# A change to a kernel

A Trainium2 kernel in raw Bass. Each change is traced through the code before it is run; then its result is given, and at the end why.

## The inputs

From the reference program:

~~~python
D_MODEL = 1024
BATCH = 1
SEQ = 256
DEPTH = 2
N_A = DEPTH // 2
N_B = DEPTH - N_A
H_A = 16
NOPE_A = 64
ROPE_A = 32
V_A = 64
Q_LORA = 768
KV_LORA = 256
WIDTH_A = H_A * V_A
QBLOCK = 128
H_B = 16
HD_B = 64
WIDTH_B = H_B * HD_B
MOBA_BLOCK = 256
MOBA_TOPK = 3
QCHUNK = 8
THETA = 10000.0
LN_EPS = 1e-5
RMS_EPS = 1e-6
ALPHA = (2 * DEPTH) ** 0.25
BETA = (8 * DEPTH) ** (-0.25)
DEPTH_2 = 1
EPS = 1e-6
GRID_W = 64
D_MIX = D_MODEL
GLA_HEADS = 4
GLA_DK = 64
GLA_DV = 128
GLA_KEY_WIDTH = GLA_HEADS * GLA_DK
GLA_WIDTH = GLA_HEADS * GLA_DV
GLA_GATE_RANK = 16
GLA_GATE_NORM = 16.0
GLA_CHUNK = 64
ATT_HEADS = 8
ATT_KV_HEADS = 2
ATT_HEAD_DIM = 64
ATT_WIDTH = ATT_HEADS * ATT_HEAD_DIM
ATT_KV_WIDTH = ATT_KV_HEADS * ATT_HEAD_DIM
Q_BLOCK = 128
ROPE_THETA = 10000.0
N_GROUPS = 8
EXPERTS_PER_GROUP = 8
N_EXPERTS = N_GROUPS * EXPERTS_PER_GROUP
TOP_K = 2
D_EXPERT = 512
MOE_BLOCK = 128
D_IN = 2336
_drawn_inputs = setup_inputs
def setup_inputs(seed=0):
    out = dict(first_inputs(seed))
    for name, value in second_inputs(seed + 1).items():
        if name != "x":
            out[name + "_2"] = value
    return out
def setup_inputs(seed=0):
    import zlib
    import numpy as np
    out = dict(_drawn_inputs(seed))
    spreads = {}
    factors = {'mla_q_norm': 8.0,
     'mla_kv_norm': 8.0,
     'gla_up_fwd_bias_2': 3.324,
     'gla_up_bwd_bias_2': 2.951,
     'gla_out_gain_2': 6.815,
     'q_norm_gain_2': 3.028,
     'k_norm_gain_2': 4.171,
     'att_out_gain_2': 3.177,
     'norm2_gain_2': 2.891,
     'b_group_2': 6.954,
     'b_expert_2': 8.0,
     'final_gain_2': 2.834}
    for name, (base, spread) in spreads.items():
        noise = np.random.default_rng([zlib.crc32(name.encode()), seed]).standard_normal(out[name].shape)
        drawn = base * np.exp(spread * noise) if base else spread * noise
        out[name] = __import__('jax').numpy.asarray(drawn.astype(out[name].dtype))
    for name, factor in factors.items():
        out[name] = (out[name] * factor).astype(out[name].dtype)
    return out
~~~

## The kernel

This version passes the check below. Parts that the changes do not touch are left out, as marked.

~~~python
from contextlib import ExitStack
import numpy as np
import concourse.bass as bass
from concourse import mybir
ALU = mybir.AluOpType
ACT = mybir.ActivationFunctionType
AX = mybir.AxisListType
F32 = mybir.dt.float32
F32R = mybir.dt.float32r
BF16 = mybir.dt.bfloat16
I32 = mybir.dt.int32
P = 128
D = 1024
SEQ = 256
TILES = SEQ // P
KD = D // P
H = 16
NOPE, ROPE, VD = 64, 32, 64
QKD = NOPE + ROPE
Q_LORA, KV_LORA = 768, 256
HD = 64
SCALE_A = QKD ** -0.5
SCALE_B = HD ** -0.5
ALPHA = 4 ** 0.25
LN_EPS = 1e-5
RMS_EPS = 1e-6
GH, GDK, GDV = 4, 64, 128
GW = GH * GDK
CHUNK = 64
NCHUNK = SEQ // CHUNK
QH, KVH = 8, 2
NG, EPG = 8, 8
NE = NG * EPG
FE = 512
SLOTS = 32
GROUP = 4
ROUNDS = NE // GROUP
PASSES = SEQ // SLOTS
BIG = 1e30
RING = 6
SLOT = 4096
LAG = 2
BLOCKS = (
# ... lines 44 to 53 left out
JOBS = []
# ... lines 55 to 64 left out
JOB = {job: n for n, job in enumerate(JOBS)}
def block_of(job):
    name, b, _ = job
    first = min(i for i, x in enumerate(BLOCKS) if x[0] == name)
    return first if name == "mla_w_ukv" else first + b
LAST_JOB = [max(n for n, job in enumerate(JOBS) if block_of(job) == b) for b in range(len(BLOCKS))]
SPLIT = [n for n, block in enumerate(BLOCKS) if block[0] in ("mla_w_in", "moba_w_kv", "moba_w_in", "moba_w_o")]
OUT_B = next(b for b in SPLIT if BLOCKS[b][0] == "moba_w_o")
PAIR = {b: (b % 2 if BLOCKS[b][0] == "mla_w_in" else int(BLOCKS[b][0] == "moba_w_o" and BLOCKS[b][2] > 0))
        for b in SPLIT}
KV_ORDER = [(way, step) for step in range(SEQ // 64 - 1) for way in range(2)]
RSQRT = {}
# ... lines 77 to 81 left out
    RSQRT[_name] = (_n, _at, _w)
    _at += _w
RSQRT_COLS = _at
GAIN_Q, GAIN_N1, GAIN_MIX, GAIN_ROWS = 0, 8, 16, 24
def shape_constants():
    f = np.float32
    tok = np.arange(SEQ, dtype=f)
    def tiled(a):
        return a.reshape(TILES, P, -1).transpose(1, 0, 2).reshape(P, -1)
    def half_tables(dim):
        inv = f(10000.0) ** (-np.arange(0, dim, 2, dtype=f) / f(dim))
        ang = (tok[:, None] * inv[None, :]).astype(f)
        c, s = np.cos(ang), np.sin(ang)
        return tiled(np.concatenate([c, c], 1)), tiled(np.concatenate([-s, s], 1))
# ... lines 96 to 108 left out
    out = {
# ... lines 110 to 118 left out
        "iota": np.tile(np.arange(SLOTS), (P, 1)),
        "desc": np.tile(np.arange(NE, 0, -1), (P, 1)),
    }
    return {k: np.ascontiguousarray(v, dtype=f) for k, v in out.items()}
def const_layout():
    at, out = 0, {}
    for k, v in shape_constants().items():
        out[k] = (at, v.shape[1])
        at += v.shape[1]
    return out, at
def build(nc, t):
    where, const_cols = const_layout()
    with ExitStack() as ctx:
        def sb(name, shape, dt=F32):
            return ctx.enter_context(nc.sbuf_tensor(name, shape, dt))
        def sem(name):
            return ctx.enter_context(nc.semaphore(name))
        bank = [ctx.enter_context(nc.psum_tensor(f"bank{i}", [P, 512], F32)) for i in range(8)]
# ... lines 137 to 140 left out
        def shared(name, shape, at):
            return nc.alloc_sbuf_tensor_at(name, shape, F32R, offset=at)
        def aligned():
            return -(-nc.sbuf_base // 32) * 32
# ... lines 145 to 153 left out
        gate = sb("gate", [P, TILES, D])
        wide = sb("wide", [P, TILES, D])
# ... lines 156 to 163 left out
        tmp = sb("tmp", [P, 2, 1024])
# ... lines 165 to 171 left out
        rstd = sb("rstd", [P, RSQRT_COLS])
# ... lines 173 to 179 left out
        def const(name):
            a, n = where[name]
            return consts[:, a:a + n]
# ... lines 183 to 228 left out
        row_landed = sem("row_landed")
# ... lines 230 to 240 left out
        rsqrt_done = sem("rsqrt_done")
        sumsq_done = sem("sumsq_done")
        latents_normed = sem("latents_normed")
        heads_roped = sem("heads_roped")
        key_rope_placed = sem("key_rope_placed")
        scores_in_psum = sem("scores_in_psum")
        max_done = sem("max_done")
        probs_done = sem("probs_done")
        out_in_psum = sem("out_in_psum")
        out_drained = sem("out_drained")
        mixed_ready = sem("mixed_ready")
        hi_ready = sem("hi_ready")
        split_ready = sem("split_ready")
        hi_used = sem("hi_used")
        res_ready = sem("res_ready")
        ln_used = sem("ln_used")
        normed_ready = sem("normed_ready")
        gqa_ready = sem("gqa_ready")
        decay_in_psum = sem("decay_in_psum")
        decay_log = sem("decay_log")
        decay_ready = sem("decay_ready")
# ... lines 262 to 301 left out
        TR = {}
# ... lines 303 to 308 left out
        UNITS_A = UNITS_B = H * TILES
        UNITS_G = QH * TILES
        UNIT0 = {"a": 0, "b": UNITS_A, "g": UNITS_A + UNITS_B}
        OUT0 = {"a": 0, "b": 4, "g": 8}
        def state_of(way, step):
            n = 3 * way + step
            return state[:, n] if n < 4 else state_b[:, n - 4]
        def unit_of(u):
            group, tile, h = u // (8 * TILES), u // 8 % TILES, u % 8
            return 8 * group + h, tile
        def piece_of(b, piece):
            k, width = 2 * SPLIT.index(b) + piece, BLOCKS[b][3]
            at = slice(4 * width * piece, 4 * width * (piece + 1))
            return k, ring[:, b % RING, at], ring_lo[:, b % RING, at], pieces[PAIR[b]][piece][:, 0:4 * width]
        def after_block(b):
            n = SPLIT.index(b) + 1
            return SPLIT[n] if n < len(SPLIT) and SPLIT[n] == b + 1 else None
        def keys_of(kind, tile):
            return SEQ if kind == "g" else P * (tile + 1)
        @block.sync
        def _(sp):
            sp.dma_start(consts[:, 0:P], t["consts"][:, 0:P]).then_inc(ident_landed, 16)
            sp.dma_start(res[:], t["x"].rearrange("b (t p) d -> p (b t) d", p=P)).then_inc(x_landed, 16)
            for b, (name, kc, first, n) in enumerate(BLOCKS):
                slot = b % RING
                if b >= RING:
                    sp.wait_ge(proj_in_psum, LAST_JOB[b - RING] + 1)
                w = t[name]
                src = (w if name == "moba_w_kv" else w[0])[:, first:first + n].rearrange("(c p) n -> p c n", p=P)
                dst = ring[:, slot, 0:kc * n].rearrange("p (c n) -> p c n", c=kc)
                sp.dma_start(dst, src).then_inc(block_landed[slot], 16)
                if b == 1:
                    sp.dma_start(consts[:, P:], t["consts"][:, P:]).then_inc(consts_landed, 16)
            def load_expert(e, parity, waits):
                base = 3 * parity
                waits(0)
                for k, name in ((0, "w_gate_2"), (1, "w_up_2")):
                    src = t[name][0, bass.ds(e, 1)].rearrange("e (p c) f -> p (e c f)", c=KD)
                    sp.dma_start(ring[:, base + k, :], src).then_inc(gate_up_landed[parity], 16)
                waits(1)
                src = t["w_down_2"][0, bass.ds(e, 1)].rearrange("e (j p) n -> p (e j) n", p=P)
                sp.dma_start(ring[:, base + 2, :].rearrange("p (j n) -> p j n", j=4), src).then_inc(
                    down_landed[parity], 16)
            def front_done(parity):
                def waits(k):
                    slots = (3 * parity, 3 * parity + 1) if k == 0 else (3 * parity + 2,)
                    last = max(b for b in range(len(BLOCKS)) if b % RING in slots)
                    sp.wait_ge(proj_in_psum, LAST_JOB[last] + 1)
                return waits
            def expert_used(before):
                def waits(k):
                    sp.wait_ge(hidden_in_psum if k == 0 else down_in_psum, before)
                return waits
            for e in range(2):
                load_expert(e, e, front_done(e))
            with sp.Fori(0, ROUNDS - 1) as r:
                for i in range(GROUP):
                    load_expert(GROUP * r + (i + 2), i % 2, expert_used(GROUP * r + (i + 1)))
            for e in range(NE - 2, NE):
                load_expert(e, e % 2, expert_used(e - 1))
            sp.wait_ge(routing_ready, 1)
            most = sp.value_load(largest[0:1, 0:1], min_val=0, max_val=SEQ)
            with sp.If(most > SLOTS):
                with sp.Fori(1, PASSES) as p:
                    for e in range(2):
                        load_expert(e, e, expert_used(NE * p + (e - 1)))
                    with sp.Fori(0, ROUNDS - 1) as r:
                        for i in range(GROUP):
                            load_expert(GROUP * r + (i + 2), i % 2, expert_used(NE * p + GROUP * r + (i + 1)))
                    for e in range(NE - 2, NE):
                        load_expert(e, e % 2, expert_used(NE * p + (e - 1)))
            for tile in range(TILES):
                sp.wait_ge(out_ready, tile + 1)
                sp.dma_start(t["out"][0, tile * P:(tile + 1) * P, :], wide[:, tile, :]).then_inc(out_stored, 16)
            sp.wait_ge(out_stored, 16 * TILES)
        @block.gpsimd
        def _(pool):
            nc.gpsimd.memset(power[:], -0.5).then_inc(power_set, 1)
            pool.wait_ge(power_set, 1)
            for n, a, w in RSQRT.values():
                pool.wait_ge(rsqrt_asked, n + 1)
                nc.gpsimd.tensor_tensor(rstd[:, a:a + w], var[:, a:a + w], power[:, 0:w], ALU.pow).then_inc(
                    rsqrt_done, 1)
        @block.scalar
        def _(act):
            rows = ((GAIN_Q, t["mla_q_norm"], 6), (6, t["mla_kv_norm"], 2), (GAIN_N1, t["norm1_gain_2"], 8),
                    (GAIN_MIX, t["gla_out_gain_2"], 1), (GAIN_MIX + 1, t["gla_out_gain_2"], 1),
                    (GAIN_MIX + 2, t["gla_out_gain_2"], 1), (GAIN_MIX + 3, t["gla_out_gain_2"], 1),
                    (GAIN_MIX + 4, t["att_out_gain_2"], 4))
            for a, src, n in rows:
                act.dma_start(gain_rows[a:a + n, :], src[0].rearrange("(r p) -> r p", p=P)).then_inc(gains_landed, 16)
            def load_row(dst, src, signal):
                act.dma_start(dst, src.rearrange("(a n) -> a n", a=1).to_broadcast([P, src.shape[0]])).then_inc(
                    signal, 16)
            def load_ln(layer):
                load_row(ln_row[:, 0, :], t["ln_g"][layer], ln_landed)
                load_row(ln_row[:, 1, :], t["ln_b"][layer], ln_landed)
# ... lines 406 to 409 left out
            def start_job(job):
                act.wait_ge(proj_in_psum, JOB[job] + 1)
                return proj_bank[JOB[job] % 2]
            def squares(src, column, spare=tmp[:, 0, :]):
                return nc.scalar.activation(spare[:, 0:src.shape[-1]], src, ACT.Square,
                                            accum_out=small[:, column:column + 1])
            chain = [0]
            def link(ins):
                chain[0] += 1
                ins.then_inc(act_chain, 1)
                act.wait_ge(act_chain, chain[0])
            def split_hi(b, piece):
                k, w, _, hi = piece_of(b, piece)
                if piece == 0:
                    act.wait_ge(block_landed[b % RING], 16 * (b // RING + 1))
                before = [x for x in SPLIT if x < b and PAIR[x] == PAIR[b]]
                if before and piece == 0:
                    act.wait_ge(hi_used, SPLIT.index(before[-1]) + 1)
                elif before:
                    act.wait_ge(proj_in_psum, LAST_JOB[before[-1]] + 1)
                nc.scalar.copy(hi, w).then_inc(hi_ready, 1)
            def drained(jobs):
                for job in jobs:
                    following = after_block(block_of(job))
                    if following is not None and (following != OUT_B or job[2] == 0):
                        split_hi(following, job[2])
                    yield job, start_job(job)
            for piece in range(2):
                split_hi(0, piece)
            for (_, _, tile), src in drained([("mla_w_in", 0, tile) for tile in range(TILES)]):
                link(squares(src[:, 0:512], 3 * tile))
                nc.scalar.copy(wide[:, tile, 0:512], src[:]).then_inc(proj_in_sbuf, 1)
            for (_, _, tile), src in drained([("mla_w_in", 1, tile) for tile in range(TILES)]):
                link(squares(src[:, 0:256], 3 * tile + 1))
                squares(src[:, 256:512], 3 * tile + 2).then_inc(sumsq_done, 1)
                act.wait_ge(sumsq_done, tile + 1)
                nc.scalar.copy(wide[:, tile, 512:1024], src[:]).then_inc(proj_in_sbuf, 1)
            for (_, _, tile), src in drained([("mla_w_in", 2, tile) for tile in range(TILES)]):
                nc.scalar.copy(z_in[:, tile, :], src[:, 0:ROPE])
                nc.scalar.activation(gate[:, tile, 0:384], src[:, 32:416], ACT.Silu).then_inc(proj_in_sbuf, 1)
            for (_, b, tile), src in drained([("mla_w_in", b, tile) for b in (3, 4) for tile in range(TILES)]):
                a = 384 + 320 * (b - 3)
                nc.scalar.activation(gate[:, tile, a:a + 320], src[:, 0:320], ACT.Silu).then_inc(proj_in_sbuf, 1)
            for n, job in enumerate([("mla_w_uq", b, tile) for b in range(4) for tile in range(TILES)]):
                if n >= 4:
# ... lines 455 to 463 left out
                b, tile = job[1], job[2]
                nc.scalar.copy(stage[:, n % 4, 0:4 * QKD].rearrange("p (h d) -> p h d", h=4)[:, :, 0:NOPE],
                               src[:, :, 0:NOPE])
                nc.scalar.copy(val[:, tile, 256 * b:256 * b + 256].rearrange("p (h d) -> p h d", h=4),
                               src[:, :, NOPE:]).then_inc(proj_in_sbuf, 1)
            row_sum = small[:, 256:256 + 80]
            neg_max = small[:, 336:336 + 80]
            def softmax_units(kind, units):
                for u in range(units):
                    if kind == "b" and u == 11:
                        split_hi(OUT_B, 1)
                    n = UNIT0[kind] + u
                    keys = keys_of(kind, unit_of(u)[1])
                    act.wait_ge(max_done, n + 1)
                    if u >= 4:
                        act.wait_ge(tr_in_psum, TR["att_" + kind] + u - 3)
                    nc.scalar.activation(probs[:, u % 4, 0:keys], score_bank[u % 4][:, 0:keys], ACT.Exp,
                                         bias=neg_max[:, n:n + 1], accum_out=row_sum[:, n:n + 1]).then_inc(
                        probs_done, 1)
            softmax_units("a", UNITS_A)
            load_ln(0)
            def drain_output(name, after=lambda tile: None):
                for tile in range(TILES):
                    for b in range(2):
                        src = start_job((name, b, tile))
                        nc.scalar.copy(wide[:, tile, 512 * b:512 * b + 512], src[:]).then_inc(proj_in_sbuf, 1)
                    after(tile)
            def stream_squares(n, tile, spare=tmp[:, 0, :]):
                act.wait_ge(res_ready, n + tile + 1)
                squares(res[:, tile, :], 16 + n + tile, spare).then_inc(sumsq_done, 1)
                act.wait_ge(sumsq_done, n + tile + 1)
# ... lines 495 to 497 left out
            def drain_heads(name, scale, transposed):
                act.wait_ge(tr_in_psum, transposed)
                for n, (job, src) in enumerate(drained([(name, b, tile) for b in range(2) for tile in range(TILES)])):
                    nc.scalar.mul(stage[:, n, :], src[:], scale).then_inc(proj_in_sbuf, 1)
            drain_heads("moba_w_kv", 1.0, TR["k_a"] + 8)
            for (_, b, tile), src in drained([("moba_w_kv", b, tile) for b in (2, 3) for tile in range(TILES)]):
                nc.scalar.copy(val[:, tile, 512 * (b - 2):512 * (b - 1)], src[:]).then_inc(proj_in_sbuf, 1)
            drain_heads("moba_w_in", SCALE_B, TR["k_b"] + 4)
            for (_, b, tile), src in drained([("moba_w_in", b, tile) for b in (2, 3) for tile in range(TILES)]):
                nc.scalar.activation(gate[:, tile, 512 * (b - 2):512 * (b - 1)], src[:], ACT.Silu).then_inc(
                    proj_in_sbuf, 1)
            softmax_units("b", UNITS_B)
            for piece in range(2):
                split_hi(block_of(("moba_w_o", 1, 0)), piece)
            load_ln(1)
            act.wait_ge(up_zeroed, 1)
            for k, (w, b) in enumerate((("gla_up_fwd_2", "gla_up_fwd_bias_2"), ("gla_up_bwd_2", "gla_up_bwd_bias_2"))):
                act.dma_start(up_w[16 * k:16 * k + 16, GW * k:GW * k + GW], t[w][0]).then_inc(up_landed, 16)
                act.dma_start(up_w[32:33, GW * k:GW * k + GW], t[b]).then_inc(up_landed, 16)
            drain_output("moba_w_o", lambda tile: stream_squares(2, tile, gate[:, tile, :]))
            for tile in range(TILES):
                src = start_job(("w_in_2", 0, tile))
                nc.scalar.copy(z_in[:, tile, :], src[:, 0:32])
# ... lines 521 to 545 left out
                src = start_job(("w_in_2", 3, tile))
                nc.scalar.copy(val[:, tile, 0:512], src[:]).then_inc(proj_in_sbuf, 1)
            for tile in range(TILES):
                src = start_job(("w_in_2", 4, tile))
                nc.scalar.activation(gate[:, tile, 0:512], src[:], ACT.Silu).then_inc(proj_in_sbuf, 1)
            for tile in range(TILES):
                act.wait_ge(gla_intra, tile + 1)
                nc.scalar.copy(wide[:, tile, 0:512], proj_bank[tile][:]).then_inc(gla_copied, 1)
            softmax_units("g", UNITS_G)
            load_row(norm2_row, t["norm2_gain_2"][0], row_landed)
            load_row(final_row, t["final_gain_2"], row_landed)
            for src, a, n in ((t["w_group_2"], 0, NG), (t["w_expert_2"], NG, NE)):
                act.dma_start(router_w[:, :, a:a + n], src[0].rearrange("(p c) n -> p c n", c=KD)).then_inc(
                    row_landed, 16)
            drain_output("w_out_2", lambda tile: stream_squares(4, tile))
            act.wait_ge(logits_in_psum, 1)
            nc.scalar.copy(small[:, 0:144], proj_bank[0][:, 0:144]).then_inc(proj_in_sbuf, 1)
            act.wait_ge(mask_ready, 1)
            nc.scalar.activation(g_exp, g_diff, ACT.Exp).then_inc(gates_exp, 1)
# ... lines 565 to 588 left out
        def _(dve):
            chain = [0]
            def link(ins):
                chain[0] += 1
                ins.then_inc(dve_chain, 1)
                dve.wait_ge(dve_chain, chain[0])
            def rsqrt(name):
                n, a, w = RSQRT[name]
                dve.wait_ge(rsqrt_done, n + 1)
                return rstd[:, a:a + w]
            def ask(name, ins):
                ins.then_inc(rsqrt_asked, 1)
            def variances(name):
                n, a, w = RSQRT[name]
                return var[:, a:a + w]
            tr = [0]
            def drain(dst, gain=None, rows=P, width=512):
                n = tr[0]
                dve.wait_ge(tr_in_psum, n + 1)
# ... lines 608 to 611 left out
                else:
                    blocks = width // P
                    ins = nc.vector.tensor_tensor(dst, src, gain.rearrange("p (c a) -> p c a", a=1).to_broadcast(
                        [P, blocks, P]), ALU.mult)
                ins.then_inc(tr_in_sbuf, 1)
                tr[0] += 1
            def drain_split(tile):
                for half in range(2):
                    n = tr[0]
                    dve.wait_ge(tr_in_psum, n + 1)
                    src = tr_bank[n % 2][:].rearrange("p (c s) -> p c s", s=P)
                    at = (slice(None), slice(4 * half, 4 * half + 4), slice(tile * P, tile * P + P))
                    link(nc.vector.tensor_copy(xt_hi[at], src))
                    nc.vector.tensor_tensor(xt_lo[at], src, xt_hi[at].bitcast(F32), ALU.subtract).then_inc(
                        tr_in_sbuf, 1)
                    tr[0] += 1
            def split_lo(b, pieces=(0, 1)):
                for piece in pieces:
                    k, w, lo, hi = piece_of(b, piece)
                    dve.wait_ge(hi_ready, k + 1)
                    nc.vector.tensor_tensor(lo, w, hi.bitcast(F32), ALU.subtract).then_inc(split_ready, 1)
            def split_lo_half(b, half):
                k, w, lo, hi = piece_of(b, 1)
                n = w.shape[-1] // 2
                at = (slice(None), slice(n * half, n * half + n))
                dve.wait_ge(hi_ready, k + 1)
                ins = nc.vector.tensor_tensor(lo[at], w[at], hi[at].bitcast(F32), ALU.subtract)
                if half == 1:
                    ins.then_inc(split_ready, 1)
            def drain_xt(gains=None, tiles=range(TILES)):
                for tile in tiles:
                    for half in range(2):
                        g = None if gains is None else gain_cols[:, gains + 4 * half:gains + 4 * half + 4]
                        drain(xt[:, 4 * half:4 * half + 4, tile * P:tile * P + P], g)
            for tile in range(TILES):
                drain_split(tile)
            split_lo(0)
            split_lo(1)
# ... lines 650 to 678 left out
            for tile in range(TILES):
                nc.vector.tensor_scalar(wide[:, tile, 0:Q_LORA], wide[:, tile, 0:Q_LORA],
                                        r[:, 2 * tile:2 * tile + 1], None, ALU.mult)
                nc.vector.tensor_scalar(wide[:, tile, Q_LORA:D], wide[:, tile, Q_LORA:D],
                                        r[:, 2 * tile + 1:2 * tile + 2], None, ALU.mult).then_inc(latents_normed, 1)
            split_lo(3)
            split_lo(4)
# ... lines 686 to 690 left out
                def over_heads(a):
                    return a.rearrange("p (h d) -> p h d", h=1).to_broadcast([P, heads, a.shape[-1]])
# ... lines 693 to 705 left out
            def q_a_rope(n):
                b, tile = n // TILES, n % TILES
                dve.wait_ge(proj_in_sbuf, JOB["mla_w_uq", b, tile] + 1)
                x = stage[:, n % 4, 0:4 * QKD].rearrange("p (h d) -> p h d", h=4)[:, :, NOPE:QKD]
                rope_a(x, 4, tile, x).then_inc(heads_roped, 1)
                dve.wait_ge(heads_roped, n + 1)
            def heads_out(dst, n, per, rows):
                b, tile = n // TILES, n % TILES
                drain(dst[0:rows, per * b:per * b + per, tile * P:tile * P + P], rows=rows, width=per * P)
# ... lines 715 to 728 left out
            inverse = small[:, 416:416 + 80]
            def attention(kind, units, depth, out_of, tail, beside=()):
                for u in range(units + depth + 1):
                    if u < units:
                        n = UNIT0[kind] + u
                        dve.wait_ge(scores_in_psum, n + 1)
                        nc.vector.tensor_reduce(neg_max[:, n:n + 1], score_bank[u % 4][:, 0:keys_of(kind, unit_of(u)[1])],
                                                AX.X, ALU.max, negate=True).then_inc(max_done, 1)
                    if u in beside:
                        beside[u]()
                    m = u - depth
                    if 0 <= m < units:
                        keys = keys_of(kind, unit_of(m)[1])
                        drain(probs_t[:, m % 2, 0:keys].rearrange("p (c s) -> p c s", s=P), width=keys)
                    if m == units - 1:
                        tail()
                    m = u - depth - 1
                    if m >= 0 and m % 8 == 7:
                        group, tile = m // (8 * TILES), unit_of(m)[1]
                        sums = row_sum[:, UNIT0[kind] + m - 7:UNIT0[kind] + m + 1]
                        inv = inverse[:, 8 * tile:8 * tile + 8]
                        dve.wait_ge(probs_done, UNIT0[kind] + m + 1)
                        link(nc.vector.reciprocal(inv, sums))
                        dve.wait_ge(out_in_psum, OUT0[kind] + group * TILES + tile + 1)
                        dst = out_of(tile, group)
                        link_out = nc.vector.tensor_tensor(
                            dst.rearrange("p (h d) -> p h d", h=8),
                            out_bank[tile][:].rearrange("p (h d) -> p h d", h=8),
                            inv.rearrange("p (h a) -> p h a", a=1).to_broadcast([P, 8, HD]), ALU.mult)
                        link_out.then_inc(out_drained, 1)
                        dve.wait_ge(out_drained, OUT0[kind] + group * TILES + tile + 1)
                        if kind != "g":
                            g = gate[:, tile, 512 * group:512 * group + 512]
                            nc.vector.tensor_tensor(dst, dst, g, ALU.mult).then_inc(mixed_ready, 1)
            def half_of(tile, group):
                return wide[:, tile, 512 * group:512 * group + 512]
            attention("a", UNITS_A, 3, half_of, lambda: drain_xt(tiles=[0]))
            drain_xt(tiles=[1])
            split_lo(block_of(("moba_w_kv", 0, 0)))
            def rms_of_stream(name, first_ready, tile):
                rs, column = f"{name}t{tile}", 16 + first_ready + tile
                dve.wait_ge(sumsq_done, first_ready + tile + 1)
                ask(rs, nc.vector.tensor_scalar(variances(rs), small[:, column:column + 1], 1 / D, RMS_EPS,
                                                ALU.mult, ALU.add))
                return rsqrt(rs)
            def post_norm(layer, name):
                stats = small[:, 128:140].rearrange("p (c s) -> p c s", c=2)
                for tile in range(TILES):
                    for b in range(2):
                        half = slice(512 * b, 512 * b + 512)
                        dve.wait_ge(proj_in_sbuf, JOB[name, b, tile] + 1)
                        link(nc.vector.scalar_tensor_tensor(res[:, tile, half], res[:, tile, half], ALPHA,
                                                            wide[:, tile, half], ALU.mult, ALU.add))
                        last = nc.vector.bn_stats(stats[:, b, :], res[:, tile, half])
                    link(last)
                    link(nc.vector.bn_aggr(small[:, 140:142], small[:, 128:140]))
                    rs = f"ln{layer}t{tile}"
                    ask(rs, nc.vector.tensor_scalar(variances(rs), small[:, 141:142], LN_EPS, None, ALU.add))
                    r = rsqrt(rs)
                    link(nc.vector.tensor_scalar(res[:, tile, :], res[:, tile, :], small[:, 140:141], r,
                                                 ALU.subtract, ALU.mult))
                    if tile == 0:
                        dve.wait_ge(ln_landed, 32 * (layer + 1))
                    link(nc.vector.tensor_tensor(res[:, tile, :], res[:, tile, :], ln_row[:, 0, :], ALU.mult))
                    nc.vector.tensor_tensor(res[:, tile, :], res[:, tile, :], ln_row[:, 1, :], ALU.add).then_inc(
                        res_ready, 1)
                    dve.wait_ge(res_ready, 2 * layer + tile + 1)
                    if tile == 1:
                        nc.vector.memset(small[:, 142:143], 0.0).then_inc(ln_used, 1)
                        dve.wait_ge(ln_used, layer + 1)
                    if layer == 0:
                        drain_split(tile)
                    else:
                        r = rms_of_stream("norm1", 2, tile)
                        nc.vector.tensor_scalar(wide[:, tile, :], res[:, tile, :], r, None, ALU.mult).then_inc(
                            normed_ready, 1)
                        drain_xt(GAIN_N1, [tile])
            post_norm(0, "mla_w_o")
            def rope_b(x, tile, heads, cos, sin, swap, n):
                def over_heads(a):
                    return a.rearrange("p (h d) -> p h d", h=1).to_broadcast([P, heads, HD])
                def split(a):
                    a = a.rearrange("p (h d) -> p h d", h=heads)
                    if swap == "halves":
                        return a[:, :, 0:HD // 2], a[:, :, HD // 2:HD]
                    a = a.rearrange("p h (d two) -> p h d two", two=2)
                    return a[:, :, :, 0], a[:, :, :, 1]
# ... lines 816 to 831 left out
            def heads_b(name, base, dst):
                for b in range(4):
                    following = after_block(block_of((name, b, 0)))
                    split_lo(following, (0, 1) if following != OUT_B else (0,))
                    for n in (2 * b - 2, 2 * b - 1) if b in (1, 2) else ():
                        heads_out(dst, n, 4, P)
                    for n in (2 * b, 2 * b + 1) if b < 2 else ():
                        tile = n % TILES
                        dve.wait_ge(proj_in_sbuf, JOB[name, b, tile] + 1)
                        rope_b(stage[:, n, :], tile, 8, const("cos_b")[:, HD * tile:HD * tile + HD],
                               const("sin_b")[:, HD * tile:HD * tile + HD], "halves", n).then_inc(heads_roped, 1)
                        dve.wait_ge(heads_roped, base + n + 1)
            heads_b("moba_w_kv", 8, k_b)
            heads_b("moba_w_in", 12, q_b)
            attention("b", UNITS_B, 3, half_of, lambda: drain_split(0),
                      {13: lambda: split_lo_half(OUT_B, 0), 15: lambda: split_lo_half(OUT_B, 1)})
            split_lo(block_of(("moba_w_o", 1, 0)))
            drain_split(1)
            nc.vector.memset(up_w, 0.0).then_inc(up_zeroed, 1)
            post_norm(1, "moba_w_o")
            nc.vector.memset(masked, 0.0)
            nc.vector.memset(z_t[32:33, :], 1.0)
            for tile in range(TILES):
                drain(z_t[0:32, tile * P:tile * P + P].rearrange("p (c s) -> p c s", s=P), rows=32, width=P)
            for tile in range(TILES):
                dve.wait_ge(decay_log, tile + 1)
                nc.vector.scalar_tensor_tensor(decay[:, tile, :], out_bank[tile][:], 0.0,
                                               probs[:, 2 * tile:2 * tile + 2, :].rearrange("p a b -> p (a b)"),
                                               ALU.min, ALU.subtract).then_inc(decay_ready, 1)
            dve.wait_ge(proj_in_sbuf, JOB["w_in_2", 1, 1] + 1)
            v = variances("qk")
# ... lines 863 to 883 left out
            for tile in range(TILES):
                drain(gla_t[:, :, tile * P:tile * P + P])
            dve.wait_ge(tr_in_sbuf, TR["gla"] + 2)
            for n, (tile, way) in enumerate([(i, j) for i in range(TILES) for j in range(2)]):
                at = slice(tile * P, tile * P + P)
# ... lines 889 to 925 left out
                        last.then_inc(gla_masked, 1)
                dve.wait_ge(gla_copied, tile + 1)
                dve.wait_ge(gla_inter, tile + 1)
                for odd in range(2):
                    o = wide[:, tile, 0:512].rearrange("p (a o e) -> p a o e", a=2, o=2)[:, :, odd, :]
                    last = nc.vector.tensor_tensor(o, o, out_bank[odd][:, 0:256].rearrange("p (a e) -> p a e", a=2),
                                                   ALU.add)
                last.then_inc(gla_summed, 1)
            dve.wait_ge(gla_summed, 2)
            def gla_variances():
                v = variances("gla")
                for tile in range(TILES):
                    o = wide[:, tile, 0:512]
                    link(nc.vector.tensor_tensor(tmp[:, tile, 0:512], o, o, ALU.mult))
                    link(nc.vector.tensor_reduce(v[:, 4 * tile:4 * tile + 4],
                                                 tmp[:, tile, 0:512].rearrange("p (h d) -> p h d", h=4), AX.X, ALU.add))
                ask("gla", nc.vector.tensor_scalar(v, v, 1 / GDV, RMS_EPS, ALU.mult, ALU.add))
            def gla_scaled(tile):
                r = rsqrt("gla")
                o = wide[:, tile, 0:512].rearrange("p (h d) -> p h d", h=4)
                link(nc.vector.tensor_tensor(o, o, r[:, 4 * tile:4 * tile + 4].rearrange(
                    "p (h a) -> p h a", a=1).to_broadcast([P, 4, GDV]), ALU.mult))
                link(nc.vector.tensor_tensor(wide[:, tile, 0:512], wide[:, tile, 0:512], gate[:, tile, 0:512],
                                             ALU.mult))
            def att_variance(tile):
                v = variances(f"att{tile}")
                link(nc.vector.tensor_tensor(tmp[:, tile, 0:512], wide[:, tile, 512:1024], wide[:, tile, 512:1024],
                                             ALU.mult))
                link(nc.vector.tensor_reduce(v, tmp[:, tile, 0:512], AX.X, ALU.add))
                ask(f"att{tile}", nc.vector.tensor_scalar(v, v, 1 / 512, RMS_EPS, ALU.mult, ALU.add))
            def att_scaled(tile):
                nc.vector.tensor_scalar(wide[:, tile, 512:1024], wide[:, tile, 512:1024], rsqrt(f"att{tile}"), None,
                                        ALU.mult).then_inc(mixed_ready, 1)
            attention("g", UNITS_G, 3, lambda tile, group: wide[:, tile, 512:1024],
                      lambda: drain_xt(GAIN_MIX, [0]),
                      {5: gla_variances, 8: lambda: gla_scaled(0), 11: lambda: gla_scaled(1),
                       13: lambda: att_variance(0), 15: lambda: att_scaled(0)})
            att_variance(1)
            att_scaled(1)
            drain_xt(GAIN_MIX, [1])
            for tile in range(TILES):
                for b in range(2):
                    half = slice(512 * b, 512 * b + 512)
                    dve.wait_ge(proj_in_sbuf, JOB["w_out_2", b, tile] + 1)
                    last = nc.vector.tensor_tensor(res[:, tile, half], res[:, tile, half], wide[:, tile, half], ALU.add)
# ... lines 971 to 981 left out
            def over_tiles(a):
                return a.rearrange("p (t n) -> p t n", t=1).to_broadcast([P, TILES, a.shape[-1]])
            def over(a, n):
                return a.rearrange("p (t n) -> p t n", n=1).to_broadcast([P, TILES, n])
            def view(a, n):
                return tmp[:, 0, a:a + TILES * n].rearrange("p (t n) -> p t n", t=TILES)
# ... lines 988 to 990 left out
            def first_max(x, n, top, is_top, work, best, out):
                link(nc.vector.tensor_reduce(top, x, AX.X, ALU.max))
                link(nc.vector.tensor_tensor(is_top, x, over(top, n), ALU.is_equal))
                link(nc.vector.tensor_tensor(work, is_top, over_tiles(const("desc")[:, NE - n:NE]), ALU.mult))
                link(nc.vector.tensor_reduce(best, work, AX.X, ALU.max))
                link(nc.vector.tensor_tensor(out, work, over(best, n), ALU.is_equal))
            g_top, g_best = scal[:, 0:2], scal[:, 2:4]
            g_is, g_work, g_hot = view(0, NG), view(16, NG), view(32, NG)
            first_max(g_log, NG, g_top, g_is, g_work, g_best, g_hot)
            nc.vector.tensor_tensor(view(48, NG), g_log, over(g_top, NG), ALU.subtract).then_inc(mask_ready, 1)
            g_low = view(64, NG)
            link(nc.vector.tensor_scalar(g_low, g_hot, -1.0, BIG, ALU.add, ALU.mult))
# ... lines 1003 to 1013 left out
            first_max(e2, NE, top2, e_is, e_work, best2, hot2)
            nc.vector.tensor_tensor(top_diff, top2, top1, ALU.subtract).then_inc(mask_ready, 1)
            mask = view(768, NE)
            nc.vector.tensor_tensor(mask, hot1, hot2, ALU.add).then_inc(mask_ready, 1)
            dve.wait_ge(gates_exp, 2)
            g_sum = small[:, 180:182]
# ... lines 1020 to 1034 left out
            def expert_rounds(rounds, base):
                with dve.Fori(0, rounds) as r:
# ... lines 1037 to 1063 left out
                    for k in range(4):
                        tile, half = k // 2, k % 2
                        dve.wait_ge(sum_in_psum, 4 * n + (k + 1))
                        dst = res[:, tile, 512 * half:512 * half + 512]
                        nc.vector.tensor_tensor(dst, dst, bank[5 + k % 3][:], ALU.add).then_inc(sum_added, 1)
            expert_rounds(ROUNDS, 0)
            dve.wait_ge(sum_added, 4 * ROUNDS)
# ... lines 1071 to 1086 left out
        def _(pe):
            tr = [0]
            def transposes(blocks):
                n = tr[0]
                if n >= 2:
                    pe.wait_ge(tr_in_sbuf, n - 1)
                for i, x in enumerate(blocks):
                    rows, cols = x.shape[0], x.shape[-1]
                    last = nc.tensor.transpose(tr_bank[n % 2][0:cols, P * i:P * i + rows], x, ident[0:rows, 0:rows])
                last.then_inc(tr_in_psum, 1)
                tr[0] += 1
            def transpose_rows(src, tile, half):
                transposes([src[:, tile, P * c:P * c + P] for c in range(4 * half, 4 * half + 4)])
# ... lines 1100 to 1140 left out
            def project_split(name, b):
                for piece in range(2):
                    for tile in range(TILES):
                        project_piece((name, b, tile), piece)
            def xt_ready():
                pe.wait_ge(tr_in_sbuf, tr[0])
            def attention(kind, units, depth, scores, values, tail):
                for u in range(units + depth + 1):
                    if u < units:
                        n = UNIT0[kind] + u
                        h, tile = unit_of(u)
                        keys = keys_of(kind, tile)
                        if u >= 4:
                            pe.wait_ge(probs_done, n - 3)
                        lhs, rhs = scores(h, tile, keys)
                        causal = kind != "g"
                        last = nc.tensor.matmul(score_bank[u % 4][:, 0:keys], lhs, rhs, start=True, stop=not causal)
                        if causal:
                            last = nc.tensor.matmul(score_bank[u % 4][:, keys - P:keys], ident_b[:], causal_b[:],
                                                    start=False, stop=True)
                        last.then_inc(scores_in_psum, 1)
                    m = u - depth
                    if 0 <= m < units:
                        pe.wait_ge(probs_done, UNIT0[kind] + m + 1)
                        transposes([probs[:, m % 4, P * k:P * k + P] for k in range(keys_of(kind, unit_of(m)[1]) // P)])
                    if m == units - 1:
                        tail()
                    m = u - depth - 1
                    if m >= 0:
                        h, tile = unit_of(m)
                        group = h // 8
                        pe.wait_ge(tr_in_sbuf, TR["att_" + kind] + m + 1)
                        if h % 8 == 0 and group:
                            pe.wait_ge(out_drained, OUT0[kind] + tile + 1)
                        blocks = keys_of(kind, tile) // P
                        for k in range(blocks):
                            last = nc.tensor.matmul(out_bank[tile][:, HD * (h % 8):HD * (h % 8) + HD],
                                                    probs_t[:, m % 2, P * k:P * k + P], values(h, k),
                                                    start=(k == 0), stop=(k == blocks - 1))
                        if h % 8 == 7:
                            last.then_inc(out_in_psum, 1)
# ... lines 1182 to 1197 left out
            def staged_heads(n, width):
                return [stage[:, n % 4, width * i:width * i + width] for i in range(4)]
# ... lines 1200 to 1215 left out
            def scores_a(h, tile, keys):
                return q_a[0:QKD, h, tile * P:tile * P + P], k_a[0:QKD, h, 0:keys]
            def values_ab(h, k):
                return val[:, k, HD * h:HD * h + HD]
            def mixed_transposed(before, tile):
                for half in range(2):
                    pe.wait_ge(mixed_ready, before + 2 * half + tile + 1)
                    transpose_rows(wide, tile, half)
            def output_projection(name, transposed):
                def both_pieces(job):
                    for piece in range(2):
                        project_piece(job, piece)
                take = both_pieces if name == "moba_w_o" else project
                xt_ready()
                take((name, 0, 0))
                transposed(1)
                take((name, 1, 0))
                xt_ready()
                for b in range(2):
                    take((name, b, 1))
# ... lines 1236 to 1244 left out
            def heads_back(n, roped):
                pe.wait_ge(heads_roped, roped + n + 1)
                transposes(staged_heads(n, P))
# ... lines 1248 to 1254 left out
            def scores_b(h, tile, keys):
                at = slice(HD * (h % 2), HD * (h % 2) + HD)
                return q_b[at, h // 2, tile * P:tile * P + P], k_b[at, h // 2, 0:keys]
            attention("b", UNITS_B, 3, scores_b, values_ab, lambda: mixed_transposed(4, 0))
            output_projection("moba_w_o", lambda tile: mixed_transposed(4, tile))
# ... lines 1260 to 1318 left out
            def chunk_scores(j):
                tile, way, odd = j // 4, j // 2 % 2, j % 2
                at = slice(tile * P, tile * P + P)
                rows = slice(GDK * odd, GDK * odd + GDK)
                if j == 0:
                    pe.wait_ge(state_ready, len(KV_ORDER))
                if j >= 2:
                    pe.wait_ge(gla_masked, j - 1)
                for pair in range(2):
                    last = nc.tensor.matmul(score_bank[odd][:, P * pair:P * pair + P], exp_k[rows, way, pair, at],
                                            exp_q[rows, way, pair, at], start=True, stop=True)
                last.then_inc(gla_scores, 1)
# ... lines 1331 to 1360 left out
                                                start=(way == 0), stop=(way == 1))
                last.then_inc(gla_intra, 1)
            pe.wait_ge(gla_copied, 2)
            pe.wait_ge(gla_summed, 2)
            def scores_g(h, tile, keys):
                at = slice(HD * (h % 2), HD * (h % 2) + HD)
                return q_g[at, h // 2, tile * P:tile * P + P], k_g[at, h // (QH // KVH), 0:keys]
            def mixed_g_transposed(tile):
                pe.wait_ge(mixed_ready, 8 + tile + 1)
                for half in range(2):
                    transpose_rows(wide, tile, half)
            attention("g", UNITS_G, 3, scores_g,
                      lambda h, k: att_kv[:, k, 128 + HD * (h // (QH // KVH)):128 + HD * (h // (QH // KVH)) + HD],
                      lambda: mixed_g_transposed(0))
            output_projection("w_out_2", mixed_g_transposed)
            for tile in range(TILES):
                pe.wait_ge(routed_ready, tile + 1)
                for half in range(2):
                    transpose_rows(wide, tile, half)
# ... lines 1380 to 1452 left out
def kernel(**inputs):
    import concourse.bacc as bacc
    from concourse.bass_utils import run_bass_kernel_spmd as run
    nc = bacc.Bacc("TRN2", target_bir_lowering=False, num_devices=1,
                   dynamic_dma_scratch_size=1024)
    arrays = {name: np.ascontiguousarray(a) for name, a in inputs.items()}
    arrays["consts"] = np.concatenate(list(shape_constants().values()), axis=1)
    t = {name: nc.dram_tensor(f"in_{name}", a.shape, F32, kind="ExternalInput").ap() for name, a in arrays.items()}
    t["out"] = nc.dram_tensor("out_0", inputs["x"].shape, F32, kind="ExternalOutput").ap()
    build(nc, t)
    r = run(nc, [{f"in_{name}": a for name, a in arrays.items()}], core_ids=[0])
    return r.results[0]["out_0"]
~~~

## The check

Each version is built for the chip and then run in the instruction-level simulator with its race detector on. The run must end, and the outputs must be finite and agree with the reference within bounds. A version can fail by a data race, a semaphore race, a deadlock, NaN or inf, wrong values, a read of memory that it has not written, or a refusal by the build. The simulator fills memory that was never written with NaN and refuses most reads of bytes that still belong to an earlier tile.

## Change 1, to the kernel above

~~~diff
--- before.py
+++ after.py
@@ -249,6 +249,8 @@
         out_in_psum = sem("out_in_psum")
         out_drained = sem("out_drained")
         mixed_ready = sem("mixed_ready")
+        gla_normed = sem("gla_normed")
+        gla_gated = sem("gla_gated")
         hi_ready = sem("hi_ready")
         split_ready = sem("split_ready")
         hi_used = sem("hi_used")
@@ -383,12 +385,23 @@
             sp.wait_ge(out_stored, 16 * TILES)
         @block.gpsimd
         def _(pool):
+            def scale_gla_heads(r, n):
+                pool.wait_ge(rsqrt_done, n + 1)
+                for tile in range(TILES):
+                    o = wide[:, tile, 0:512]
+                    o3 = o.rearrange("p (h d) -> p h d", h=4)
+                    nc.gpsimd.tensor_tensor(o3, o3, r[:, 4 * tile:4 * tile + 4].rearrange(
+                        "p (h a) -> p h a", a=1).to_broadcast([P, 4, GDV]), ALU.mult).then_inc(gla_normed, 1)
+                    pool.wait_ge(gla_normed, tile + 1)
+                    nc.gpsimd.tensor_tensor(o, o, gate[:, tile, 0:512], ALU.mult).then_inc(gla_gated, 1)
             nc.gpsimd.memset(power[:], -0.5).then_inc(power_set, 1)
             pool.wait_ge(power_set, 1)
-            for n, a, w in RSQRT.values():
+            for name, (n, a, w) in RSQRT.items():
                 pool.wait_ge(rsqrt_asked, n + 1)
                 nc.gpsimd.tensor_tensor(rstd[:, a:a + w], var[:, a:a + w], power[:, 0:w], ALU.pow).then_inc(
                     rsqrt_done, 1)
+                if name == "gla":
+                    scale_gla_heads(rstd[:, a:a + w], n)
         @block.scalar
         def _(act):
             rows = ((GAIN_Q, t["mla_q_norm"], 6), (6, t["mla_kv_norm"], 2), (GAIN_N1, t["norm1_gain_2"], 8),
@@ -470,8 +483,6 @@
             neg_max = small[:, 336:336 + 80]
             def softmax_units(kind, units):
                 for u in range(units):
-                    if kind == "b" and u == 11:
-                        split_hi(OUT_B, 1)
                     n = UNIT0[kind] + u
                     keys = keys_of(kind, unit_of(u)[1])
                     act.wait_ge(max_done, n + 1)
@@ -507,8 +518,9 @@
                 nc.scalar.activation(gate[:, tile, 512 * (b - 2):512 * (b - 1)], src[:], ACT.Silu).then_inc(
                     proj_in_sbuf, 1)
             softmax_units("b", UNITS_B)
+            split_hi(OUT_B, 1)
             for piece in range(2):
-                split_hi(block_of(("moba_w_o", 1, 0)), piece)
+                split_hi(OUT_B + 1, piece)
             load_ln(1)
             act.wait_ge(up_zeroed, 1)
             for k, (w, b) in enumerate((("gla_up_fwd_2", "gla_up_fwd_bias_2"), ("gla_up_bwd_2", "gla_up_bwd_bias_2"))):
@@ -552,6 +564,7 @@
                 act.wait_ge(gla_intra, tile + 1)
                 nc.scalar.copy(wide[:, tile, 0:512], proj_bank[tile][:]).then_inc(gla_copied, 1)
             softmax_units("g", UNITS_G)
+            act.wait_ge(gla_gated, 2)
             load_row(norm2_row, t["norm2_gain_2"][0], row_landed)
             load_row(final_row, t["final_gain_2"], row_landed)
             for src, a, n in ((t["w_group_2"], 0, NG), (t["w_expert_2"], NG, NE)):
@@ -630,14 +643,6 @@
                     k, w, lo, hi = piece_of(b, piece)
                     dve.wait_ge(hi_ready, k + 1)
                     nc.vector.tensor_tensor(lo, w, hi.bitcast(F32), ALU.subtract).then_inc(split_ready, 1)
-            def split_lo_half(b, half):
-                k, w, lo, hi = piece_of(b, 1)
-                n = w.shape[-1] // 2
-                at = (slice(None), slice(n * half, n * half + n))
-                dve.wait_ge(hi_ready, k + 1)
-                ins = nc.vector.tensor_tensor(lo[at], w[at], hi[at].bitcast(F32), ALU.subtract)
-                if half == 1:
-                    ins.then_inc(split_ready, 1)
             def drain_xt(gains=None, tiles=range(TILES)):
                 for tile in tiles:
                     for half in range(2):
@@ -843,9 +848,9 @@
                         dve.wait_ge(heads_roped, base + n + 1)
             heads_b("moba_w_kv", 8, k_b)
             heads_b("moba_w_in", 12, q_b)
-            attention("b", UNITS_B, 3, half_of, lambda: drain_split(0),
-                      {13: lambda: split_lo_half(OUT_B, 0), 15: lambda: split_lo_half(OUT_B, 1)})
-            split_lo(block_of(("moba_w_o", 1, 0)))
+            attention("b", UNITS_B, 3, half_of, lambda: drain_split(0))
+            split_lo(OUT_B, (1,))
+            split_lo(OUT_B + 1)
             drain_split(1)
             nc.vector.memset(up_w, 0.0).then_inc(up_zeroed, 1)
             post_norm(1, "moba_w_o")
@@ -932,21 +937,14 @@
                                                    ALU.add)
                 last.then_inc(gla_summed, 1)
             dve.wait_ge(gla_summed, 2)
-            def gla_variances():
+            def gla_squares(tile):
                 v = variances("gla")
-                for tile in range(TILES):
-                    o = wide[:, tile, 0:512]
-                    link(nc.vector.tensor_tensor(tmp[:, tile, 0:512], o, o, ALU.mult))
-                    link(nc.vector.tensor_reduce(v[:, 4 * tile:4 * tile + 4],
-                                                 tmp[:, tile, 0:512].rearrange("p (h d) -> p h d", h=4), AX.X, ALU.add))
-                ask("gla", nc.vector.tensor_scalar(v, v, 1 / GDV, RMS_EPS, ALU.mult, ALU.add))
-            def gla_scaled(tile):
-                r = rsqrt("gla")
-                o = wide[:, tile, 0:512].rearrange("p (h d) -> p h d", h=4)
-                link(nc.vector.tensor_tensor(o, o, r[:, 4 * tile:4 * tile + 4].rearrange(
-                    "p (h a) -> p h a", a=1).to_broadcast([P, 4, GDV]), ALU.mult))
-                link(nc.vector.tensor_tensor(wide[:, tile, 0:512], wide[:, tile, 0:512], gate[:, tile, 0:512],
-                                             ALU.mult))
+                o = wide[:, tile, 0:512]
+                link(nc.vector.tensor_tensor(tmp[:, tile, 0:512], o, o, ALU.mult))
+                link(nc.vector.tensor_reduce(v[:, 4 * tile:4 * tile + 4],
+                                             tmp[:, tile, 0:512].rearrange("p (h d) -> p h d", h=4), AX.X, ALU.add))
+                if tile == TILES - 1:
+                    ask("gla", nc.vector.tensor_scalar(v, v, 1 / GDV, RMS_EPS, ALU.mult, ALU.add))
             def att_variance(tile):
                 v = variances(f"att{tile}")
                 link(nc.vector.tensor_tensor(tmp[:, tile, 0:512], wide[:, tile, 512:1024], wide[:, tile, 512:1024],
@@ -958,7 +956,7 @@
                                         ALU.mult).then_inc(mixed_ready, 1)
             attention("g", UNITS_G, 3, lambda tile, group: wide[:, tile, 512:1024],
                       lambda: drain_xt(GAIN_MIX, [0]),
-                      {5: gla_variances, 8: lambda: gla_scaled(0), 11: lambda: gla_scaled(1),
+                      {4: lambda: gla_squares(0), 6: lambda: gla_squares(1),
                        13: lambda: att_variance(0), 15: lambda: att_scaled(0)})
             att_variance(1)
             att_scaled(1)
@@ -1367,6 +1365,7 @@
                 return q_g[at, h // 2, tile * P:tile * P + P], k_g[at, h // (QH // KVH), 0:keys]
             def mixed_g_transposed(tile):
                 pe.wait_ge(mixed_ready, 8 + tile + 1)
+                pe.wait_ge(gla_gated, tile + 1)
                 for half in range(2):
                     transpose_rows(wide, tile, half)
             attention("g", UNITS_G, 3, scores_g,
~~~

### Trace

**Step 1. The hunks.**
- H1: new semaphores `gla_normed`, `gla_gated`.
- H2 (GpSimd): after the "gla" pow, `scale_gla_heads` scales `wide[:, tile, 0:512]` by `rstd` and by `gate[:, tile, 0:512]`. It touches `rsqrt_done`, `gla_normed`, `gla_gated`.
- H3 (ScalarE): `split_hi(OUT_B, 1)` leaves unit 11 of softmax "b".
- H4 (ScalarE): it returns after `softmax_units("b", ...)`; `block_of(("moba_w_o", 1, 0))` becomes `OUT_B + 1`.
- H5 (ScalarE): `act.wait_ge(gla_gated, 2)` after softmax "g".
- H6, H7 (VectorE): `split_lo_half` is removed; `split_lo(OUT_B, (1,))` and `split_lo(OUT_B + 1)` follow attention "b".
- H8, H9 (VectorE): `gla_variances` becomes `gla_squares(tile)` at units 4 and 6; `gla_scaled` is removed.
- H10 (TensorE): `pe.wait_ge(gla_gated, tile + 1)` before the transposes of `wide`.

**Step 2. Indices and counts of the split (H3, H4, H7).** `block_of` returns `first + b`, and `OUT_B` is the first `moba_w_o` block, so `OUT_B + 1` is the old value. With k the index from `piece_of`, ScalarE still issues pieces in the order (OUT_B,0), (OUT_B,1), (OUT_B+1,0), (OUT_B+1,1). VectorE consumes them in that order, with one `split_ready` increment each, as `half == 1` gave before. `dve.wait_ge(hi_ready, k + 1)` therefore names the same copy as before.

**Step 3. Can the later split close a cycle?** ScalarE reaches `split_hi(OUT_B, 1)` after unit 31 of softmax "b". For piece 1 the wait is `proj_in_psum >= LAST_JOB[before[-1]] + 1`, a `moba_w_in` job finished before attention began. VectorE's loop runs u = 0..35. The tail `drain_split(0)` falls at u = 34 (m = 31) and needs TensorE's `mixed_transposed(4, 0)`. That waits `mixed_ready >= 5` and `>= 7`, given at m = 7 and m = 23 (u = 27). At u = 35 VectorE waits `out_in_psum >= 8`, which TensorE gives at its own u = 35, before `output_projection`. VectorE then runs `split_lo(OUT_B, (1,))`, whose `hi_ready` depends only on ScalarE's copy. TensorE's first job `take((name, 0, 0))` needs both pieces. The wait on `split_ready` sits in `project_piece`, which is left out; the count it sees is unchanged. `split_hi(OUT_B + 1, ...)` keeps its place and its waits. The printed waits form a chain, not a cycle.

**Step 4. GpSimd operands (H2).** `wide`, `gate` and `rstd` come from `sb(...)`: SBUF, F32, so the ban on PSUM for GpSimd is not touched. `o3` is [128, 4, 128], and the factor is [128, 4, 1] broadcast to [128, 4, 128] along the free dimension. Every operand covers partitions 0 to 127 in place, so each Q7 core reads its own 16. The Trainium skill does not say whether a zero-step input is treated differently on GpSimd.

**Step 5. Is `wide[:, tile, 0:512]` ready when GpSimd writes it?** VectorE passes `dve.wait_ge(gla_summed, 2)`. At u = 4 and u = 6 it reads `o` in linked instructions, and `link` waits for completion. The `ask("gla", ...)` at u = 6 comes after all four links. GpSimd waits `rsqrt_asked >= n + 1`, issues the pow, then waits `rsqrt_done >= n + 1` before reading `rstd`. Tile 0: the scale raises `gla_normed` to 1, the wait needs 1, the gating raises `gla_gated` to 1. Tile 1: the values are 2, 2, 2. The tile 0 gating and the tile 1 scale have no wait between them and touch different rows of `wide`. The ask order is still gla (6), att0 (13), att1, matching before.

**Step 6. Is `gate[:, tile, 0:512]` written before GpSimd reads it?** ScalarE writes it with Silu for job `("w_in_2", 4, tile)`, incrementing `proj_in_sbuf`. The old reader, VectorE, reached the read after `gla_copied` and `probs_done` waits on later ScalarE instructions. GpSimd's read follows `rsqrt_asked`, raised by VectorE at u = 6, after `dve.wait_ge(gla_copied, tile + 1)` for both tiles and after drains of probability transposes for m = 0..3. The Trainium skill, "PSUM — Partial Sum Buffer", calls the ScalarE queue strict FIFO. A direct VectorE wait on those `proj_in_sbuf` counts is not printed (lines 863 to 925 are partly left out). The new reader inherits every wait VectorE had passed by u = 6, and the printed waits the old reader gained between u = 6 and u = 11 are of the same kind: later ScalarE units only.

**Step 7. Waits lost with `gla_scaled` (H8).** VectorE loses `rsqrt("gla")` and four links. Does VectorE later touch `wide[:, :, 0:512]`, `gate` or that part of `rstd` unordered? In attention "g", `dst` is `wide[:, tile, 512:1024]`, disjoint columns, and `kind != "g"` skips `gate`. `att_variance(0)` at u = 13 rewrites `tmp[:, 0, 0:512]`, last read by the linked reduce at u = 4. `att_scaled(0)` waits `rsqrt_done` for att0, whose pow now queues behind four GpSimd instructions. Those depend only on the u = 6 ask, so the cost is delay.

**Step 8. TensorE's read (H10).** `mixed_ready >= 9` used to imply the scaling, because VectorE did it earlier. Now `gla_gated >= 1` guards tile 0 at the tail (u = 18), and `>= 2` guards tile 1 inside `output_projection`. `gla_gated` has one producer and two increments. The value 1 could only be misread if tile 1's gating finished first, and that gating is issued after the wait `gla_normed >= 2`, for an instruction queued behind tile 0's gating on every core. The Trainium skill, "TensorE: Matmul & The Clock Gate", notes GpSimd is strict FIFO per Q7. An instruction's increment needs all eight cores finished. TensorE reaching u = 18 is not needed for the ask at u = 6, so this wait is met.

**Step 9. Later writers of `wide` and `gate` (H5).** `drain_output("w_out_2", ...)` overwrites `wide[:, tile, 0:512]` on ScalarE, and the `load_row` DMAs may land in memory shared with `gate` (their declarations are left out). Both stand after `act.wait_ge(gla_gated, 2)`. The ask at u = 6 needs ScalarE units up to 3 only, all issued earlier, so that wait cannot block its own producer. VectorE's later use of `wide` follows `proj_in_sbuf` for `w_out_2`, which carries GpSimd's completion through ScalarE.

**Step 10. Forecast.** The arithmetic is the same two fp32 products, and the counts of the split are unchanged. No fault was followed to a failure. The riskiest new access is GpSimd's in-place write of `wide[:, tile, 0:512]`: `pool.wait_ge(rsqrt_asked, n + 1)` closes it in front, and `pe.wait_ge(gla_gated, tile + 1)` with `act.wait_ge(gla_gated, 2)` close it behind. The `gate` read of step 6 is the remaining doubt. The version should pass.

Verdict before the run: it passes the check (chance of passing: 80 in 100).

### Result

The version passed the check.

## Why change 1 passed

A near version failed with a data race:

~~~text
RaceCondition: Single-core race (core 0)
WRITE(gate) without proper synchronization with prior op READ(gate) which is Pool instruction #17, but this WRITE is only synchronized with Pool instructions through #14. The current op is SDMA packets on HWDGE queue of Activation (qActDynamicHW) engines 0,1,2,3,4,5,6,7,8,9,10,11,12,13,14,15 (#20 on engine 0).
Prior Instruction I-330 :  PL TensorTensor wait:S[gla_normed]>=1 out=[dt.float32@wide_set:[[2048, 128], [1, 512]]] in=[dt.float32@wide_set:[[2048, 128], [1, 512]], dt.float32@gate_set:[[2048, 128], [1, 512]]] op=AluOpType.mult  update:S[gla_gated]++1
[cut]
~~~

From that version to this one:

~~~diff
--- before.py
+++ after.py
@@ -565,4 +565,5 @@
                 nc.scalar.copy(wide[:, tile, 0:512], proj_bank[tile][:]).then_inc(gla_copied, 1)
             softmax_units("g", UNITS_G)
+            act.wait_ge(gla_gated, 2)
             load_row(norm2_row, t["norm2_gain_2"][0], row_landed)
             load_row(final_row, t["final_gain_2"], row_landed)
~~~

The change moves the gating read of `gate[:, tile, 0:512]` from VectorE to GpSimd. The weak place is the next writer of `gate`. The near version's message names the pair. The earlier access is I-330, the Pool multiply `nc.gpsimd.tensor_tensor(o, o, gate[:, tile, 0:512], ALU.mult)` for tile 0 (`wait:S[gla_normed]>=1`, `update:S[gla_gated]++1`). The later one is a write of `gate` by a DMA on `qActDynamicHW`, one of the `load_row` or `router_w` loads after `softmax_units("g", UNITS_G)`. The declarations of `norm2_row`, `final_row` and `router_w` are left out, so which of these loads it is cannot be read off.

In the original kernel, VectorE's linked `gla_scaled` reads ran at u = 8 and 11. ScalarE's last unit waits on `max_done` from u = 15, which ordered those reads before the loads. With the read on GpSimd, that chain covers Pool only through #14, and the read is #17.

`act.wait_ge(gla_gated, 2)` closes the gap. Each gating instruction adds 1, so the value 2 means both tiles' reads are complete before ScalarE issues the DMAs. The rule comes from the message: a write must be synchronized with the prior read. The Trainium skill, "DMA: Bandwidth & Descriptors", adds that DMA engines do not wait on semaphores; the issuing sequencer does. A run on the chip: not run.

The trace in hindsight. Step 9 decided it: it placed the `load_row` DMAs behind `act.wait_ge(gla_gated, 2)` and guessed, with the declarations left out, that they share memory with `gate`. The message confirms a ScalarE-queue DMA writes `gate`. Step 10 ranked the write of `wide` as riskiest, while the shown race is on the `gate` read.

Step 6 says "drains of probability transposes for m = 0..3". `beside[u]()` runs before the drain of `m = u - depth`, so the ask at u = 6 follows m = 0..2 only. Step 9's "ScalarE units up to 3" has the same slip: the ask needs units 0..2. Step 6 is also wrong that the old reader had passed `probs_done` waits and gained waits on "later ScalarE units only". VectorE's first `probs_done` wait in attention "g" comes at u = 11, after `gla_scaled(1)`. Apart from its own links, its printed waits in the loop before that are `scores_in_psum` and `tr_in_psum`, which carry ScalarE's progress through TensorE, and `rsqrt_done` from GpSimd.

Step 3 rested on the left-out `project_piece`, and step 6 left the Silu write in doubt. The pass settles both for the simulator, and shows the build accepts step 4's broadcast operand.

To carry over. When a read moves to another engine, find the next writer of those bytes, DMAs into aliased buffers included. Check that its issuing engine waits, directly or through a chain such as the one by `max_done`, for the new reader's completion before the write.
